# A change to a kernel

A Trainium2 kernel in raw Bass for eight cores. Each change is traced through the code before it is run; then its result is given, and at the end why.

## The inputs

From the reference program:

~~~python
D_MODEL = 2048
BATCH = 1
SEQ = 512
DEPTH = 1
HEAD_DIM = 128
N_Q_HEADS = 8
N_KV_HEADS = 2
GQA_GROUP = N_Q_HEADS // N_KV_HEADS
ATTN_WIDTH = N_Q_HEADS * HEAD_DIM
KV_WIDTH = N_KV_HEADS * HEAD_DIM
WINDOW = 128
BLOCK = 128
N_BUCKETS = 32
MAX_DISTANCE = 128
HY_WIDTH = D_MODEL - ATTN_WIDTH
HY_ORDER = 2
SHORT_CONV = 3
POS_BANDS = 16
POS_EMB = 1 + 2 * POS_BANDS
FILTER_HIDDEN = 64
FAST_DECAY_PCT = 0.3
SLOW_DECAY_PCT = 1.5
DECAY_TARGET = 1e-2
MIX_WIDTH = ATTN_WIDTH + HY_WIDTH
IN_COLS = ATTN_WIDTH + 2 * KV_WIDTH + (HY_ORDER + 1) * HY_WIDTH
NORM_GROUP = 128
N_KEYS = 128
N_EXPERTS = N_KEYS * N_KEYS
PEER_HEADS = 8
PEER_QDIM = 256
PEER_QHALF = PEER_QDIM // 2
PEER_TOPK = 16
PEER_CHUNK = 128
NEG = -1e30
kernel_name = "hymba_swa_hyena_peer_deepnorm"
_drawn_inputs = setup_inputs
def setup_inputs(seed: int = 0) -> dict:
    key = jax.random.key(seed)
    ks = iter(jax.random.split(key, 40))
    beta = (8.0 * DEPTH) ** (-0.25)
    def nrm(shape, scale):
        return jax.random.normal(next(ks), shape, jnp.float32) * scale
    L = DEPTH
    return {
        "x": nrm((BATCH, SEQ, D_MODEL), 1.0),
        "ln0_g": 1.0 + nrm((D_MODEL,), 0.02),
        "ln0_b": nrm((D_MODEL,), 0.02),
        "rel_bias": nrm((N_BUCKETS, N_Q_HEADS), 0.5),
        "w_in": nrm((L, D_MODEL, IN_COLS), D_MODEL ** -0.5),
        "sink": nrm((L, N_Q_HEADS), 0.5),
        "conv_w": nrm((L, SHORT_CONV, (HY_ORDER + 1) * HY_WIDTH), 0.6),
        "conv_b": nrm((L, (HY_ORDER + 1) * HY_WIDTH), 0.02),
        "f_w1": nrm((L, POS_EMB, FILTER_HIDDEN), POS_EMB ** -0.5),
        "f_b1": nrm((L, FILTER_HIDDEN), 0.1),
        "f_freq1": 1.0 + nrm((L, FILTER_HIDDEN), 0.1),
        "f_w2": nrm((L, FILTER_HIDDEN, FILTER_HIDDEN), FILTER_HIDDEN ** -0.5),
        "f_b2": nrm((L, FILTER_HIDDEN), 0.1),
        "f_freq2": 1.0 + nrm((L, FILTER_HIDDEN), 0.1),
        "f_w3": nrm((L, FILTER_HIDDEN, HY_ORDER * 2 * HY_WIDTH), FILTER_HIDDEN ** -0.5),
        "hy_bias": nrm((L, HY_ORDER, HY_WIDTH), 0.1),
        "mix_norm_g": 1.0 + nrm((L, MIX_WIDTH), 0.02),
        "w_out": nrm((L, MIX_WIDTH, D_MODEL), beta * MIX_WIDTH ** -0.5),
        "ln1_g": 1.0 + nrm((L, D_MODEL), 0.02),
        "ln1_b": nrm((L, D_MODEL), 0.02),
        "peer_wq": nrm((L, D_MODEL, PEER_HEADS * PEER_QDIM), D_MODEL ** -0.5),
        "peer_subkeys": nrm((L, 2, N_KEYS, PEER_QHALF), PEER_QHALF ** -0.5),
        "peer_u": nrm((L, N_EXPERTS, D_MODEL), D_MODEL ** -0.5),
        "peer_v": nrm((L, N_EXPERTS, D_MODEL), beta),
        "ln2_g": 1.0 + nrm((L, D_MODEL), 0.02),
        "ln2_b": nrm((L, D_MODEL), 0.02),
    }
def setup_inputs(seed=0):
    import zlib
    import numpy as np
    out = dict(_drawn_inputs(seed))
    spreads = {}
    factors = {'sink': 64.0, 'ln2_g': 8.071, 'ln2_b': 7.757}
    for name, (base, spread) in spreads.items():
        noise = np.random.default_rng([zlib.crc32(name.encode()), seed]).standard_normal(out[name].shape)
        drawn = base * np.exp(spread * noise) if base else spread * noise
        out[name] = __import__('jax').numpy.asarray(drawn.astype(out[name].dtype))
    for name, factor in factors.items():
        out[name] = (out[name] * factor).astype(out[name].dtype)
    return out
~~~

## The kernel

This version passes the check below. Parts that the changes do not touch are left out, as marked.

~~~python
import math
from contextlib import ExitStack
import numpy as np
import concourse.bass as bass
from concourse import mybir
F32 = mybir.dt.float32
F32R = mybir.dt.float32r
U32 = mybir.dt.uint32
ALU = mybir.AluOpType
ACT = mybir.ActivationFunctionType
AX_X = mybir.AxisListType.X
CORES = 8
P = 128
D = 2048
T = 512
KC = D // P
TT = T // P
OWN = T // CORES
OWN_AT = 128
WIN = 320
NQ, NKV = 8, 2
PAIRS_Q = NQ // 2
HY = 1024
HC = HY // P
# ... lines 25 to 27 left out
NFILT = 64
PH, TOPK, NKEYS = 8, 16, 128
PICKS = PH // 2 * TOPK
# ... lines 31 to 41 left out
UNIT = 256
UNITS = 2 * HY // UNIT
KB = 1024
class Scope(ExitStack):
    def __init__(self, nc, at, prefix="", last=False):
        super().__init__()
        self.prefix, self.last = prefix, last
        self.nc, self.at, self.base = nc, int(at), -(-nc.sbuf_base // 64) * 64
    def sb(self, name, shape, dt=F32):
        tile = self.nc.alloc_sbuf_tensor_at(self.prefix + name, shape, dt, offset=self.base + self.at)
        self.at += -(-4 * math.prod(shape[1:]) // 64) * 64
        assert self.base + self.at <= self.nc.sbuf_usable_end, name
        return tile
    def ps(self, name, shape):
        return self.enter_context(self.nc.psum_tensor(self.prefix + name, shape, F32))
    def sem(self, name):
        sem = self.enter_context(self.nc.semaphore(self.prefix + name))
        if not self.last:
            self.callback(self.nc.sync.sem_clear, sem)
        return sem
class Chain:
    def __init__(self, engine, sem):
        self.engine, self.sem, self.links = engine, sem, 0
# ... lines 65 to 68 left out
    def link(self, ins):
        self.engine.wait_ge(self.sem, self.mark(ins))
# ... lines 71 to 73 left out
class WeightSplit:
    def __init__(self, s, name, raw, raw_landed, weights, split, n_blocks):
        self.raw, self.raw_landed, self.weights, self.split, self.n = raw, raw_landed, weights, split, n_blocks
        self.places = split.shape[1]
        self.hi_ready = s.sem(f"{name}_hi_ready")
        self.lo_ready = [s.sem(f"{name}_lo_ready{i}") for i in range(2)]
        self.block_done = s.sem(f"{name}_block_done")
# ... lines 81 to 89 left out
    def high(self, act, n):
# ... lines 91 to 94 left out
        for i in (2 * n, 2 * n + 1):
            act.wait_ge(self.raw_landed[i % RAW], 16 * (i // RAW + 1))
            act.activation(self.part(i, 0), self.raw[:, i % RAW, :], ACT.Copy).then_inc(self.hi_ready, 1)
# ... lines 98 to 105 left out
class GroupNorm:
    def __init__(self, s, small, name, groups, ready):
        n = groups * OWN
        self.ready = ready
        self.squares = small.sb(f"{name}_squares", [P, n])
        self.rms = small.sb(f"{name}_rms", [P, n])
        self.eps = small.sb(f"{name}_eps", [P, 1])
        self.eps_set = s.sem(f"{name}_eps_set")
        self.mixed = s.sem(f"{name}_mixed")
        self.squared = s.sem(f"{name}_squared")
        self.summed = s.sem(f"{name}_summed")
        self.rooted = s.sem(f"{name}_rms_ready")
    def set_eps(self, dve):
        dve.memset(self.eps[:, :], 1e-6).then_inc(self.eps_set, 1)
    def square(self, act, mix, i):
# ... lines 121 to 127 left out
    def root(self, act, sums, i):
# ... lines 129 to 133 left out
        act.activation(self.rms[:, :], sums, ACT.Sqrt, bias=self.eps[:, :], scale=1.0 / P).then_inc(self.rooted, 1)
# ... lines 135 to 138 left out
class RowNorm:
    def __init__(self, s, small, name, rows):
        self.rows = rows
        self.stats = small.sb(f"{name}_stats", [P, 4, 6])
        self.mv = small.sb(f"{name}_meanvar", [P, 2])
        self.std = small.sb(f"{name}_std", [P, 1])
        self.rstd = small.sb(f"{name}_rstd", [P, 1])
        self.shift = small.sb(f"{name}_shift", [P, 1])
        self.eps = small.sb(f"{name}_eps", [P, 1])
        self.eps_set = s.sem(f"{name}_eps_set")
        self.var_ready = s.sem(f"{name}_var_ready")
        self.std_ready = s.sem(f"{name}_std_ready")
        self.ready = s.sem(f"{name}_scale_ready")
# ... lines 152 to 158 left out
    def root(self, act):
# ... lines 160 to 162 left out
        act.activation(self.std[0:n, :], self.mv[0:n, 1:2], ACT.Sqrt, bias=self.eps[0:n, :]).then_inc(self.std_ready, 1)
# ... lines 164 to 206 left out
def opening_stage(nc, early_at, prelude_at, w_at, a, xs, y_norm, consts, hidden, hidden_parts, bias, bias_landed, rcol, g_stored, w):
    with Scope(nc, early_at) as early, Scope(nc, prelude_at) as pre, Scope(nc, w_at) as s:
# ... lines 209 to 213 left out
        rows = pre.sb("bias_rows_sb", [NQ, 512])
        z = pre.sb("posT_sb", [n_pos, T])
        w1s = pre.sb("w1_sb", [n_pos, NFILT])
        w2s = pre.sb("w2_sb", [NFILT, P])
        cols = pre.sb("filter_cols", [P, 4])
        arg = pre.sb("sin_arg", [P, T])
        turns = pre.sb("sin_turns", [P, T])
        decay = s.sb("decay", [P, 2, TT, UNIT])
# ... lines 222 to 228 stand in the diff
        s.at = w_at + 4 * 2 * SLOTS * WB
        G = s.sb("spectrum_piece", [P, 2, 2, 2, UNIT])
        sums = s.sb("taps_sum_difference", [P, 2, 2, TT, UNIT])
        hy_bias_rows.append(s.sb("hy_bias_row1", [1, HY]))
        even = s.sb("even_part", [P, 2, UNIT])
        norm_row = s.sb("norm_row", [1, UNIT])
        lag0_row = s.sb("lag0_row", [1, UNIT])
        ln_cols = s.sb("norm0_cols", [P, 2, KC])
# ... lines 237 to 247 left out
        landed = s.sem("filter_net_landed")
# ... lines 249 to 252 left out
        decay_landed = [s.sem(f"decay_landed{i}") for i in range(HY // UNIT)]
# ... lines 254 to 259 left out
        w3_split = s.sem("w3_split_ready")
# ... lines 261 to 292 left out
        def tokens(t):
            return slice(t // 2 + 2 * P * (t % 2), 2 * P * (t % 2 + 1), 2)
        @block.sync
        def _(sp):
            sp.dma_start(z[:, :], a["posT"]).then_inc(landed, 16)
            sp.dma_start(w1s[:, :], a["f_w1"]).then_inc(landed, 16)
            sp.dma_start(w2s[:, :], a["f_w2"]).then_inc(landed, 16)
            sp.dma_start(cols[:, :], a["filter_cols"]).then_inc(landed, 16)
# ... lines 301 to 305 left out
            def load_w3(p):
                pairs = a["f_w3"].rearrange("f (o d c) -> f o d c", o=2, d=2)
                for half in range(2):
                    sp.dma_start(w3[half * NFILT:(half + 1) * NFILT, p % 2, :, :, :],
                                 pairs[:, :, :, p * UNIT:(p + 1) * UNIT]).then_inc(w3_landed[p], 16)
# ... lines 311 to 329 left out
            sp.dma_start(bias_rows, rows[:, :].unsqueeze(1).to_broadcast([NQ, OWN, 512])).then_inc(rows_out, 16)
            def load_bias():
                sp.wait_ge(rows_out, 16)
                for e in range(2):
                    rows_at = bass.AP(bias_rows.tensor, 255 - OWN_AT + e * OWN * 512,
                                      [[511, OWN], [2 * OWN * 512, PAIRS_Q], [1, WIN]])
                    sp.dma_start(bias[e * OWN:(e + 1) * OWN, :, :], rows_at).then_inc(bias_landed, 16)
                load_first_pieces(sp, w.raw, w.raw_landed, w.weights)
            for u in range(UNITS):
                o, c = unit(u)
                for j in range(2):
# ... lines 341 to 344 left out
                    sp.dma_start(a["spectra"][o, 2 * (c // UNIT) + j], G[:, m % 2, :, :, :]).then_inc(g_stored[m % 2], 16)
# ... lines 346 to 354 left out
        def _(pe):
            pe.wait_ge(landed, 16 * N_NET)
            for task, i in TASKS:
                if task == "hidden":
                    if i == 0:
                        pe.matmul(misc_ps[0:NFILT, :], w1s[:, :], z[:, :], start=True, stop=True).then_inc(misc_ready, 1)
                    else:
                        pe.wait_ge(sines, 1)
                        pe.matmul(misc_ps[:, :], w2s[:, :], hidden[0:NFILT, :], start=True, stop=True
                                  ).then_inc(misc_ready, 1)
                elif task == "bias":
# ... lines 366 to 368 left out
                elif task == "taps":
                    u, t = i // TT, i % TT
                    if i == 0:
                        pe.wait_ge(hidden_split, 1)
                    if t == 0:
                        pe.wait_ge(w3_split, u + 1)
                    if i >= 2:
                        pe.wait_ge(decayed, i - 1)
# ... lines 377 to 383 stand in the diff
                        pe.wait_ge(rows_sb, 1)
                        pe.wait_ge(constants_landed, 48)
                    else:
                        pe.wait_ge(norm_kept, i)
                    pe.wait_ge(abs_added, i + 1)
                    abs_sum = abs_taps[:, i % 2, 0, :]
                    pe.matmul(misc_ps[:, 0:UNIT], consts["ones"][:, :], abs_sum, start=True, stop=True)
                    for x in range(UNIT // P):
                        mm = pe.matmul(misc_ps[:, UNIT + x:UNIT + x + 1], abs_sum[:, x * P:(x + 1) * P],
# ... lines 393 to 424 left out
        def _(dve):
# ... lines 426 to 438 left out
            dve.wait_ge(landed, 16 * N_NET)
            for task, i in TASKS:
                if task == "hidden":
                    sine_argument(i)
                elif task == "hidden_parts":
                    dve.wait_ge(hidden_hi, 1)
                    low = hidden_parts[NFILT:P, :]
                    dve.tensor_tensor(low, hidden[NFILT:P, :], low.bitcast(F32), ALU.subtract).then_inc(hidden_split, 1)
                elif task == "bias":
                    dve.wait_ge(misc_ready, MISC_BIAS)
                    dve.tensor_tensor(rows[:, :], misc_ps[0:NQ, :], mask[:, :], ALU.add).then_inc(rows_sb, 1)
# ... lines 450 to 493 left out
                elif task == "combine":
# ... lines 495 to 499 left out
                    dve.tensor_tensor(G[:, i % 2, :, 1, :], even[:, :, :], odd, ALU.subtract).then_inc(combined, 1)
# ... lines 501 to 503 left out
        def _(pool):
            def low_part(n):
                t, q = n // 4, n % 4
                pool.wait_ge(hi_ready, n + 1)
                at = (slice(None), slice(4 * q, 4 * q + 4), slice(t * P, (t + 1) * P))
                pool.tensor_tensor(xs[:, 1][at], y_norm[:, n % 2, :, :], xs[:, 0][at].bitcast(F32), ALU.subtract
                                   ).then_inc(lo_ready, 1)
            for task, i in TASKS:
                if task == "w3":
                    if i % 2 == 0:
                        pool.wait_ge(w3_landed[i // 2], 32)
                    forward, backward = (w3[:, i // 2 % 2, i % 2, d, :] for d in range(2))
                    pool.tensor_tensor(w3_mix[:, i % 2, 0, :], forward, backward, ALU.add)
                    pool.tensor_tensor(w3_mix[:, i % 2, 1, :], forward, backward, ALU.subtract).then_inc(w3_mixed, 1)
# ... lines 518 to 525 stand in the diff
                    pool.wait_ge(abs_ready, 2 * u + 2)
                    pool.tensor_tensor(pairs, pairs, abs_taps[:, u % 2, 2:4, :], ALU.add).then_inc(abs_paired, 1)
                    pool.wait_ge(abs_paired, u + 1)
                    pool.tensor_tensor(abs_taps[:, u % 2, 0, :], abs_taps[:, u % 2, 0, :], abs_taps[:, u % 2, 1, :], ALU.add
                                       ).then_inc(abs_added, 1)
                elif task == "turn" and i >= 1:
# ... lines 532 to 537 left out
        def _(act):
            for task, i in TASKS:
# ... lines 540 to 543 left out
                elif task == "hidden_parts":
                    act.wait_ge(sines, 2)
                    act.activation(hidden_parts[:, :], hidden[:, :], ACT.Copy).then_inc(hidden_hi, 1)
                elif task == "w3":
                    act.wait_ge(w3_mixed, i + 1)
                    if i >= 2:
                        act.wait_ge(h_ready, TT * (i - 1))
                        act.wait_ge(w3_split, i - 1)
                    act.activation(w3_hi[:, i % 2, :, :], w3_mix[:, i % 2, :, :], ACT.Copy).then_inc(w3_hi_ready, 1)
# ... lines 553 to 559 left out
                elif task == "scale":
# ... lines 561 to 563 left out
                    act.activation(std[:, i:i + 1], mv[:, i, 1:2], ACT.Sqrt, bias=eps[:, :]).then_inc(std_ready, 1)
# ... lines 565 to 570 left out
                elif task == "combine":
# ... lines 572 to 574 left out
                    act.activation(even[:, :, :], piece_ps[:, i % 2, 0, :].rearrange("p (a c) -> p a c", a=2),
                                   ACT.Copy).then_inc(even_kept, 1)
# ... lines 577 to 606 left out
    after = {("hy", 0): [("values", 0), ("queries", 0)], ("hy", 1): [("scores", 0)], ("hy", 4): [("queries", 1)],
             ("hy", 10): [("x2_side", 0), ("attn_squares", 0)], ("hy", 11): [("attn_norm", 0)],
             ("hy", 13): [("x2_side", 1)]}
# ... lines 610 to 621 left out
def projection_stage(nc, at, w, xs, own, mixT, consts, bias, bias_landed, a, v_tok, x1_tok, x2,
                     rcol, gain, g_stored, hidden_at, bias_at, halves_at, attn_halves, conv_ahead):
    with Scope(nc, at) as s, Scope(nc, hidden_at) as dead, Scope(nc, bias_at) as after_bias, \
# ... lines 625 to 647 left out
        side = dead.sb("x2_side", [P, HC, OWN])
# ... lines 649 to 655 left out
        acc = s.ps("in_acc", [P, BANKS, 512])
# ... lines 657 to 690 left out
        ident_ready = s.sem("ident_rounded_ready")
# ... lines 692 to 721 left out
        def _(pe):
            def wide_block(n, kind, i):
# ... lines 724 to 731 left out
                for k in range(KC):
                    rows = slice(k * P, (k + 1) * P)
# ... lines 734 to 738 left out
            def own_rows(q):
                if q == 0:
                    pe.wait_ge(ident_ready, 1)
# ... lines 742 to 745 left out
            def own_block(n, kind, i):
# ... lines 747 to 755 left out
                for x in range(4):
                    k, cols = 4 * j + x, slice(x * 512, (x + 1) * 512)
                    hi, lo = w.block(n)[:, 0, cols], w.block(n)[:, 1, cols]
                    first, last = k == 0, k == 4 * n_parts - 1
# ... lines 760 to 836 left out
        def _(dve):
# ... lines 838 to 890 left out
            for task, i in TASKS:
# ... lines 892 to 897 left out
                elif task == "values":
# ... lines 899 to 901 left out
                    for g, bank in enumerate((T_ps, S_ps)):
                        dve.tensor_copy(vtok[:, g, 0:2, :].rearrange("p x c -> p (x c)"), bank[:, 0:2 * P])
                        last = dve.tensor_copy(vtok[0:OWN, g, 2, :], bank[0:OWN, 2 * P:3 * P])
# ... lines 905 to 934 left out
        def _(act):
# ... lines 936 to 939 left out
            for task, i in TASKS:
# ... lines 941 to 975 left out
                elif task == "probs":
# ... lines 977 to 980 left out
                    act.activation(probT[0:OWN, 2, :], T_ps[0:OWN, 2 * P:3 * P], ACT.Copy).then_inc(probT_ready, 1)
# ... lines 982 to 990 left out
                elif task == "attn_norm":
                    norm.root(act, T_ps[:, :], 0)
                    act.wait_ge(attn_normed, 1)
                    act.activation(mixA[:, :, 0, :], mixT[:, 0:NQ, :], ACT.Copy).then_inc(attn_hi, 1)
                elif task == "to_tokens":
# ... lines 996 to 998 left out
                    act.activation(dst[:, :, c:c + P], conv_ps[:, :].rearrange("p (t c) -> p t c", t=TT),
                                   ACT.Copy).then_inc(kept, 1)
                elif task == "x2_side":
                    act.wait_ge(x2_turned, i + 1)
                    act.activation(x2_raw[:, 4 * i:4 * i + 4, :].rearrange("p h t -> p (h t)"), S_ps[:, 0:4 * SIDE],
                                   ACT.Copy).then_inc(x2_kept, 1)
class LongConvs:
# ... lines 1006 to 1014 left out
    def __init__(self, s, work, dft, idft, G, Y, acc, z_tok, x1_tok, dft_landed, g_landed):
        self.dft, self.idft, self.G, self.Y, self.acc = dft, idft, G, Y, acc
        self.z_tok, self.x1_tok, self.dft_landed, self.g_landed = z_tok, x1_tok, dft_landed, g_landed
        self.even = work.sb("input_even", [P, 2, 2, UNIT])
        self.prod = work.sb("products", [P, 4, 2, 2, UNIT])
        self.im_part = work.sb("imaginary_part", [P, 4, 2, UNIT])
        self.idft_landed = s.sem("idft_landed")
        self.u_ready = s.sem("input_pieces_ready")
        self.even_kept = s.sem("input_even_kept")
        self.folded = s.sem("input_sums_ready")
        self.im_by_im = s.sem("imaginary_by_imaginary_ready")
        self.multiplied = s.sem("spectra_multiplied")
        self.re_ready = s.sem("real_products_ready")
        self.im_ready = s.sem("imaginary_products_ready")
        self.y_ready = s.sem("output_spectrum_ready")
        self.convolved = s.sem("convolved")
        self.gated = s.sem("convolution_gated")
# ... lines 1032 to 1071 left out
    def keep_even(self, act, m):
# ... lines 1073 to 1075 left out
        act.activation(self.even[:, m % 2, :, :], self.banks("piece", m)[:, 0:2, :], ACT.Copy).then_inc(self.even_kept, 1)
    def fold(self, dve, m):
# ... lines 1078 to 1081 left out
        dve.tensor_tensor(minus, even, minus, ALU.subtract).then_inc(self.folded, 1)
    def multiply(self, dve, m):
# ... lines 1084 to 1096 left out
        dve.tensor_tensor(prod[:, 0, :, :], prod[:, 0, :, :], F[:, 1, :, :], ALU.subtract).then_inc(self.re_ready, 1)
# ... lines 1098 to 1103 left out
    def combine(self, engine, m):
# ... lines 1105 to 1108 left out
        engine.tensor_tensor(im, im, self.im_part[:, m % 4, :, :], ALU.add).then_inc(self.im_ready, 1)
# ... lines 1110 to 1113 left out
        first, second = prod[:, :, 0, :], prod[:, :, 1, :]
        engine.tensor_tensor(self.Y[:, c, j, :, 0, :], first, second, ALU.add)
        engine.tensor_tensor(self.Y[:, c, j, :, 1, :], first, second, ALU.subtract).then_inc(self.y_ready, 1)
class Mixing:
    OUT_BANK = 2
    BACK_BANKS = (2, 6)
    def __init__(self, s, small, z_small, normed_small, convs, w, acc, mixT, x2, attn_halves, consts, gain):
        self.convs, self.w, self.acc, self.mixT, self.x2 = convs, w, acc, mixT, x2
        self.attn_halves, self.consts, self.gain = attn_halves, consts, gain
        self.z2 = z_small.sb("own_convolved", [OWN, 2, 512])
        self.mix = normed_small.sb("mix_twice", [P, HC, 2, OWN])
        self.landed = [s.sem(f"w_out_landed{k}") for k in range(HC)]
        self.back_ready = s.sem("own_back_ready")
        self.kept = s.sem("own_back_kept")
        self.turned = s.sem("own_back_turned")
        self.mix_ready = s.sem("hyena_mix_ready")
        self.norm = GroupNorm(s, small, "hyena_norm", 4, self.mix_ready)
        self.product_done = s.sem("out_rows_done")
        self.out_ready = s.sem("out_ready")
# ... lines 1133 to 1145 left out
    def keep(self, act, c):
# ... lines 1147 to 1149 left out
        act.activation(self.z2[:, c, :], self.acc[0:OWN, self.BACK_BANKS[c], :], ACT.Copy).then_inc(self.kept, 1)
# ... lines 1151 to 1178 left out
    def product(self, pe, k, quarters=range(4)):
        if k == 0:
            pe.wait_ge(self.mix_ready, 1)
        pe.wait_ge(self.landed[k], 16)
# ... lines 1183 to 1189 left out
    def last_products(self, pe):
        pe.wait_ge(self.mix_ready, 2)
        for q in range(4):
            for k in range(HC // 2, HC):
                if q == 0:
                    pe.wait_ge(self.landed[k], 16)
                mm = self.rows_product(pe, k, q)
# ... lines 1197 to 1205 stand in the diff
        self.rows_ready = s.sem("h1_rows_ready")
        self.h1_ready = s.sem("h1_ready")
        self.turned = s.sem("h1_turned")
        self.cols_landed = s.sem("norm1_cols_landed")
        self.hT_ready = s.sem("h1_turned_gained")
        self.hi_ready = s.sem("h1_turned_hi_ready")
        self.lo_ready = s.sem("h1_turned_lo_ready")
    @staticmethod
    def at(q):
        return slice(q * 512, (q + 1) * 512)
# ... lines 1216 to 1219 left out
    def vector_first(self, dve, link, between):
        for q in range(4):
            between(q)
            dve.wait_ge(self.mixing.out_ready, q + 1)
            last = self.norm.quarter(dve, q, self.mixing.out(q))
# ... lines 1225 to 1228 left out
        for q in range(4):
            dve.tensor_scalar(self.x1[:, self.at(q)], self.mixing.out(q)[0:OWN, :], self.norm.mv[0:OWN, 0:1],
                              self.norm.rstd[0:OWN, :], ALU.subtract, ALU.mult).then_inc(self.centred, 1)
    def gain(self, dve, q):
        dve.wait_ge(self.turned, q + 1)
        for x in range(4):
            k = 4 * q + x
            last = dve.tensor_scalar(self.hT[:, k, :], self.turn_bank(q)[:, x * OWN:(x + 1) * OWN],
                                     self.cols[:, 0, k:k + 1], self.cols[:, 1, k:k + 1], ALU.mult, ALU.add)
        last.then_inc(self.hT_ready, 1)
    def low(self, dve, q):
        ks = slice(4 * q, 4 * q + 4)
        dve.wait_ge(self.hi_ready, q + 1)
        dve.tensor_tensor(self.hT_split[:, ks, 1, :], self.hT[:, ks, :], self.hT_split[:, ks, 0, :].bitcast(F32),
                          ALU.subtract).then_inc(self.lo_ready, 1)
    def vector_second(self, dve):
        dve.wait_ge(self.cols_landed, 16)
        for q in range(4):
            self.gain(dve, q)
            if q >= 1:
# ... lines 1249 to 1259 stand in the diff
            pe.wait_ge(self.centred, q + 1)
            for k in range(4):
                c = (4 * q + k) * P
                mm = pe.transpose(self.turn_bank(q)[:, k * OWN:(k + 1) * OWN], self.x1[:, c:c + P],
                                  self.consts["ident"][0:OWN, 0:OWN])
# ... lines 1265 to 1276 stand in the diff
            act.wait_ge(self.rows_ready, q + 1)
            act.activation(self.h1[:, self.at(q)], self.acc[:, self.ROW_BANKS[q], :], ACT.Copy).then_inc(self.h1_ready, 1)
class Routing:
    NH = PH // 2
    def __init__(self, s, small, more, acc, mixing, second, w, w_raw, w_hi, w_lo, consts):
        NH = self.NH
        self.acc, self.mixing, self.second, self.consts = acc, mixing, second, consts
        self.w, self.w_raw, self.w_hi, self.w_lo = w, w_raw, w_hi, w_lo
        self.S = small.sb("key_scores", [P, NH, 2, NKEYS])
        self.best = small.sb("best", [P, NH, 2, TOPK])
        self.best_i = small.sb("best_i", [P, NH, 2, TOPK], U32)
        self.best_f = small.sb("best_f", [P, NH, 2, TOPK])
        self.cand = small.sb("candidates", [P, TOPK * TOPK])
        self.top = small.sb("top", [P, NH, TOPK])
        self.top_i = small.sb("top_i", [P, NH, TOPK], U32)
        self.part_i = small.sb("part_i", [P, 2, TOPK], U32)
        self.part_f = small.sb("part_f", [P, 2, TOPK])
        self.rows = small.sb("picked_rows", [P, 2, TOPK])
        self.minus_max = small.sb("minus_max", [P, NH])
        self.total = small.sb("softmax_total", [P, NH])
        self.gates = small.sb("gates", [P, PICKS])
        self.picks = small.sb("picks", [P, PICKS], U32)
        self.rows_q = more.sb("query_rows", [P, 512])
        self.q = more.sb("queries", [P, 4, OWN])
        self.keysT = more.sb("subkeysT", [P, 2, NKEYS])
        self.iota16 = more.sb("iota16", [P, TOPK])
        self.same = more.sb("same", [P, 2, TOPK, TOPK])
        self.landed = s.sem("subkeys_landed")
        self.w_landed = [s.sem(f"wq_landed{n}") for n in range(16)]
        self.split_hi = s.sem("wq_hi_ready")
        self.split_lo = [s.sem(f"wq_lo_ready{j}") for j in range(4)]
        self.kept = s.sem("query_rows_kept")
        self.used = s.sem("wq_chunks_used")
        self.q_turned = s.sem("queries_turned_ready")
        self.q_ready = s.sem("queries_ready")
        self.scored = s.sem("keys_scored")
        self.scores_kept = s.sem("scores_kept")
        self.chain = s.sem("routing_chain")
        self.topped = s.sem("softmax_max_ready")
        self.exps = s.sem("softmax_exp_ready")
        self.picked = s.sem("picks_ready")
    def load(self, sp, a):
        sp.dma_start(self.keysT[:, :, :], a["subkeysT"].rearrange("s d k -> d s k")).then_inc(self.landed, 16)
        sp.dma_start(self.iota16[:, :], a["iota16"].partition_broadcast(P)).then_inc(self.landed, 16)
    def split_high(self, act, j):
        act.wait_ge(self.w_landed[j], 16)
        act.wait_ge(self.mixing.product_done, j + 1)
        act.activation(self.w_hi[:, j, :], self.w_raw[:, j, :], ACT.Copy).then_inc(self.split_hi, 1)
# ... lines 1325 to 1328 left out
    def first_chunk(self, pe):
        pe.wait_ge(self.second.centred, 4)
        out = self.acc[:, Mixing.OUT_BANK, :]
        for j in range(4):
            pe.wait_ge(self.split_lo[j], 1)
            pe.wait_ge(self.second.lo_ready, j + 1)
# ... lines 1335 to 1348 left out
    def tensor(self, pe):
        acc = self.acc
        for g in range(self.NH):
            if g >= 1:
                pe.wait_ge(self.second.h1_ready, min(g, 3) if g < 3 else 4)
# ... lines 1354 to 1363 left out
            if g == 0:
                pe.wait_ge(self.landed, 32)
# ... lines 1366 to 1375 left out
    def scalar(self, act):
        acc = self.acc
        for g in range(self.NH):
# ... lines 1379 to 1382 left out
            act.activation(self.rows_q[0:n, :], acc[0:n, Mixing.OUT_BANK + g, :], ACT.Copy).then_inc(self.kept, 1)
# ... lines 1384 to 1386 left out
            act.activation(self.q[:, :, :].rearrange("p b t -> p (b t)"), acc[:, 6 + g % 2, 0:4 * OWN], ACT.Copy
                           ).then_inc(self.q_ready, 1)
            act.wait_ge(self.scored, g + 1)
            act.activation(self.S[:, g, :, :].rearrange("p s k -> p (s k)"), acc[:, g % 2, 0:2 * NKEYS], ACT.Copy
                           ).then_inc(self.scores_kept, 1)
            if g == 0:
                self.second.keep_rows(act)
    def exponentials(self, act, g):
        act.wait_ge(self.topped, g + 1)
# ... lines 1396 to 1448 stand in the diff
        for g in range(self.NH):
            at = slice(g * TOPK, (g + 1) * TOPK)
            last = dve.tensor_scalar(self.gates[:, at], self.gates[:, at], self.total[:, g:g + 1], None, ALU.mult)
        link(last)
class Experts:
# ... lines 1454 to 1460 stand in the diff
        self.X = late.sb("last_rows", [P, D // 2])
        self.gain = late.sb("norm2_gain", [P, D // 2])
        self.bias = late.sb("norm2_bias", [P, D // 2])
        self.dots = small.sb("expert_dots", [P, PICKS])
        self.weights = small.sb("expert_weights", [P, PICKS])
        self.pair_weights = small.sb("expert_pair_weights", [P, len(self.ON_TENSOR), OWN])
        self.last_index = small.sb("last_pick_quarter", [P, 1])
        self.last_picks = small.sb("last_pick_quarters", [P, 4], U32)
        self.half_fold = small.sb("half_fold", [P, P])
        self.half_apart = small.sb("half_apart", [P, P])
        self.stats = small.sb("norm2_stats", [P, 2, 6])
        self.mv = small.sb("norm2_half_meanvar", [P, 2])
        self.both = small.sb("norm2_meanvar", [P, 3])
        self.std = small.sb("norm2_std", [P, 2])
        self.rstd = small.sb("norm2_rstd", [P, 1])
        self.eps = small.sb("norm2_eps", [P, 1])
        self.landed = [s.sem(f"rows_landed{i}") for i in range(len(ring))]
        self.used = s.sem("rows_used")
        self.gelued = s.sem("gelu_ready")
        self.begun = s.sem("sums_begun")
        self.quarters = s.sem("last_row_added")
        self.pairs_ready = s.sem("pair_weights_ready")
        self.on_tensor = s.sem("rows_used_by_tensor")
        self.quarter_landed = [s.sem(f"last_row_landed{q}") for q in range(4)]
        self.last_split = s.sem("last_picks_ready")
        self.folded = s.sem("sums_folded")
        self.params_landed = s.sem("norm2_params_landed")
        self.halves_set = s.sem("norm2_halves_set")
        self.half_ready = s.sem("norm2_half_ready")
        self.both_ready = s.sem("norm2_both_ready")
        self.var_ready = s.sem("norm2_var_ready")
        self.std_ready = s.sem("norm2_std_ready")
        self.gained = s.sem("norm2_gained")
        self.ready = s.sem("norm2_ready")
    def place(self, n):
        return self.ring[n % len(self.ring)]
    def dve_sums(self, n):
        return n - sum(n > m for m in self.ON_TENSOR)
    def gather(self, pool, a, n):
        if n >= len(self.ring):
# ... lines 1501 to 1511 stand in the diff
                                    ).then_inc(self.landed[n % len(self.ring)], 16)
            return
        pool.wait_ge(self.last_split, 1)
        quarters = table.rearrange("e (q c) -> (e q) c", q=4)
        for q in range(4):
            pool.indirect_dma_start(self.place(n)[:, q * 512:(q + 1) * 512], None, quarters,
                                    bass.IndirectOffsetOnAxis(self.last_picks[:, q:q + 1], 0)
                                    ).then_inc(self.quarter_landed[q], 16)
    def split_last(self, dve, link):
        rows = self.routing.rows
        link(dve.scalar_tensor_tensor(self.last_index[:, :], rows[:, 0, TOPK - 1:TOPK], float(NKEYS),
                                      rows[:, 1, TOPK - 1:TOPK], ALU.mult, ALU.add))
        for q in range(4):
            last = dve.tensor_scalar(self.last_picks[:, q:q + 1], self.last_index[:, :], 4.0, float(q), ALU.mult, ALU.add)
        last.then_inc(self.last_split, 1)
    def wait_rows(self, engine, n):
        engine.wait_ge(self.landed[n % len(self.ring)], 16 * (n // len(self.ring) + 1))
# ... lines 1529 to 1533 left out
    def begin_sums(self, act):
        for x in range(2):
            act.activation(self.out[:, x, :], self.h1[:, :], ACT.Copy, scale=ALPHA / 4.0).then_inc(self.begun, 1)
    def gelu(self, act, g):
        at = slice(g * TOPK, (g + 1) * TOPK)
        act.wait_ge(self.used, (g + 1) * TOPK)
        act.activation(self.weights[:, at], self.dots[:, at], ACT.Gelu).then_inc(self.gelued, 1)
    def accumulate(self, dve, link):
        dve.wait_ge(self.gelued, PICKS // TOPK)
        dve.wait_ge(self.begun, 2)
        link(dve.tensor_tensor(self.weights[:, :], self.weights[:, :], self.routing.gates[:, :], ALU.mult))
        for x, n in enumerate(self.ON_TENSOR):
            dve.tensor_scalar(self.pair_weights[:, x, :], self.consts["fold"][:, 0:OWN],
                              self.weights[:, n - PICKS:n - PICKS + 1], None, ALU.mult).then_inc(self.pairs_ready, 1)
        done = PICKS
        for n in range(PICKS, self.LAST - 1):
# ... lines 1550 to 1557 left out
            dve.scalar_tensor_tensor(sums, self.place(n)[:, :], self.weights[:, n - PICKS:n - PICKS + 1], sums,
                                     ALU.mult, ALU.add).then_inc(self.used, 1)
# ... lines 1560 to 1562 left out
        for q in range(4):
# ... lines 1564 to 1566 left out
            dve.scalar_tensor_tensor(sums, self.place(n)[:, at], self.weights[:, n - PICKS:n - PICKS + 1], sums,
                                     ALU.mult, ALU.add).then_inc(self.quarters, 1)
# ... lines 1569 to 1595 left out
    def set_halves(self, dve, link):
        ident, fold = self.consts["ident"], self.consts["fold"]
# ... lines 1598 to 1607 left out
    def vector_norm(self, dve, link):
        chunks = [slice(0, 512), slice(512, D // 2)]
        banks = [self.acc[:, Mixing.OUT_BANK + x, :] for x in range(2)]
        for x in range(2):
            dve.wait_ge(self.folded, 3 + x)
            last = dve.bn_stats(self.stats[:, x, :], banks[x])
# ... lines 1614 to 1618 left out
        dve.scalar_tensor_tensor(var, apart, apart, var, ALU.mult, ALU.add).then_inc(self.var_ready, 1)
# ... lines 1620 to 1634 left out
    def root(self, act):
        act.wait_ge(self.var_ready, 1)
        act.activation(self.std[:, 0:1], self.both[:, 1:2], ACT.Sqrt, bias=self.eps[:, :]).then_inc(self.std_ready, 1)
# ... lines 1638 to 1645 left out
def mixing_and_experts_stage(nc, at, a, v_tok, x1_tok, x2, mixT, gain, attn_halves, consts, dft, G, dft_landed,
                             g_landed, stored):
    with Scope(nc, 0, last=True) as s, ExitStack() as scopes:
        def place(name):
            return scopes.enter_context(Scope(nc, at[name]))
        acc = s.ps("mixing_acc", [P, 8, 512])
        idft = place("idft").sb("idft", [P, TT, T])
        Y = place("Y").sb("output_spectrum", [P, HY // UNIT, 2, 2, 2, UNIT])
        convs = LongConvs(s, place("work"), dft, idft, G, Y, acc, v_tok, x1_tok, dft_landed, g_landed)
        rows_late = [place("w_out").sb("w_out_rows", [P, 4, D]), place("more_w_out").sb("more_w_out_rows", [P, 2, D])]
        w_out = [rows_late[0][:, k, :] for k in range(4)] + [rows_late[1][:, k, :] for k in range(2)]
# ... lines 1657 to 1670 stand in the diff
        wq += [spare[:, :], w_out[4], w_out[5], w_out[7]]
        wq += [tile[:, i, :] for tile in (in_G, in_w_out) for i in range(tile.shape[1])]
        wq = [block.rearrange("p (x c) -> p x c", x=4) for block in wq]
        in_v = place("v").sb("wq_in_v", [P, 4, 2, 512])
        wq[8:8] = [in_v[:, :, i, :] for i in range(2)]
        wq_lo = place("Y").sb("wq_lo", [P, 4, WB], F32R)
        wq_hi = place("w_out").sb("wq_hi", [P, 4, WB], F32R)
        small = place("mixT")
        routing = Routing(s, small, place("attn_halves"), acc, mixing, second, wq, in_Y, wq_hi, wq_lo, consts)
        two = place("x1").sb("expert_rows_x1", [P, 2, D])
        three = place("more_w_out").sb("expert_rows_w_out", [P, 3, D])
        ring = [two[:, 0, :], two[:, 1, :], rows_2, rows_3, place("idft").sb("expert_rows_idft", [P, D]), spare]
        ring += [three[:, i, :] for i in range(3)]
        experts = Experts(s, place("G"), small, ring, acc, h1, routing, consts)
        chain = s.sem("late_chain")
        block = s.enter_context(nc.Block())
        @block.sync
        def _(sp):
            def load_w_out(*ks):
                for k in ks:
                    sp.dma_start(w_out[k], a["w_out"][k]).then_inc(mixing.landed[k], 16)
            def load_wq(*ns):
                for n in ns:
                    sp.dma_start(wq[n], a["peer_wq"][n].rearrange("p (x c) -> p x c", x=4)).then_inc(routing.w_landed[n], 16)
            for m in (2, 3):
                convs.load_spectrum(sp, a["spectra"], m)
            sp.dma_start(idft[:, :, :], a["idft"]).then_inc(convs.idft_landed, 16)
# ... lines 1698 to 1713 left out
            sp.wait_ge(mixing.back_ready, 2)
            load_wq(0, 1, 2, 3)
            routing.load(sp, a)
            sp.wait_ge(mixing.out_ready, 4)
            load_wq(5, 6, 7)
            sp.wait_ge(second.turned, 4)
            load_wq(10)
            sp.wait_ge(routing.used, 1)
            load_wq(12, 13, 14, 15)
            sp.wait_ge(routing.used, Routing.NH)
# ... lines 1724 to 1750 left out
        def _(act):
# ... lines 1752 to 1766 left out
            act.wait_ge(routing.used, Routing.NH)
            act.wait_ge(second.h1_ready, 4)
# ... lines 1769 to 1775 left out
        def _(dve):
# ... lines 1777 to 1792 left out
            for g, n_dots in ((0, 8), (1, 16), (2, 16), (3, 24)):
                routing.pick(dve, link, g)
                if g == 0:
                    experts.set_halves(dve, link)
                    dve.wait_ge(second.h1_ready, 4)
# ... lines 1798 to 1810 left out
def build(nc, a):
    at = {}
    with Scope(nc, 0) as s:
        consts = {name: s.sb(f"{name}_sb", [P, P]) for name in ("ident", "ones", "fold")}
# ... lines 1815 to 1823 left out
        bias = s.sb("attention_bias", [P, PAIRS_Q, WIN])
# ... lines 1825 to 1845 left out
    with Scope(nc, at["x2"]) as s:
        hidden_parts = s.sb("hidden_parts", [P, T], F32R)
# ... lines 1848 to 1851 left out
    with Scope(nc, at["dft"]) as s:
        dft = s.sb("dft", [P, TT, T])
        G = s.sb("filter_spectrum", [P, 4, 2, 2, UNIT])
    with Scope(nc, at["w"]) as s:
        in_w = s.sb("in_w_split", [P, SLOTS, 2, WB], F32R)
    with Scope(nc, 0, last=True) as whole:
# ... lines 1858 to 1905 left out
def core_tables(core):
    tokens = rotation(core)
# ... lines 1908 to 1961 left out
~~~

## The check

Each version is built for the chip and then run in the instruction-level simulator with its race detector on. The run must end, and the outputs must be finite and agree with the reference within bounds. A version can fail by a data race, a semaphore race, a deadlock, NaN or inf, wrong values, a read of memory that it has not written, or a refusal by the build. The simulator fills memory that was never written with NaN and refuses most reads of bytes that still belong to an earlier tile. The race detector takes semaphore waits and drains, with what follows from them, as order. Queue order serves between TensorE's matmuls and transposes, except in the row-tile case below; on another engine it does not order a compute instruction's write after an earlier compute instruction's read, whatever the distance. It also counts as data races, when nothing orders them, two engines on one PSUM bank and 32-partition quadrant, reads included; two matmuls from different row tiles of one tiling mode into one bank and quadrant; and two Pool instructions in which different Q7 cores both read or both write the same 16 partitions, the cores being counted from each operand's start partition. A wait on an engine's compute instruction covers its earlier compute instructions. Most reads of SBUF or PSUM bytes last written under another tensor's name are refused, padding included.

## Change 1, to the kernel above

~~~diff
--- before.py
+++ after.py
@@ -222,7 +222,7 @@
         w3 = s.sb("w3_pairs", [P, 2, 2, 2, UNIT])
         w3_mix = s.sb("w3_sum_difference", [P, 2, 2, UNIT])
         w3_hi = s.sb("w3_hi", [P, 2, 2, UNIT], F32R)
-        w3_lo = s.sb("w3_lo", [NFILT, 2, 2, UNIT], F32R)
+        w3_lo = s.sb("w3_lo", [P, 2, 2, UNIT], F32R)
         hy_bias_rows = [s.sb("hy_bias_row0", [1, HY])]
         dft = s.sb("filter_dft", [P, TT, T])
         abs_taps = s.sb("abs_taps", [P, 2, TT, UNIT])
@@ -377,7 +377,7 @@
                     out = taps_ps[:, i % 2, :]
                     pe.matmul(out, hidden_parts[:, tokens(t)], w3_hi[:, u % 2, :, :].rearrange("p d c -> p (d c)"),
                               start=True, stop=False)
-                    pe.matmul(out, hidden_parts[0:NFILT, tokens(t)], w3_lo[:, u % 2, :, :].rearrange("p d c -> p (d c)"),
+                    pe.matmul(out, hidden_parts[:, tokens(t)], w3_lo[:, u % 2, :, :].rearrange("p d c -> p (d c)"),
                               start=False, stop=True).then_inc(h_ready, 1)
                 elif task == "norms":
                     if i == 0:
@@ -518,8 +518,8 @@
                     pool.wait_ge(w3_hi_ready, i + 1)
                     if i >= 2:
                         pool.wait_ge(h_ready, TT * (i - 1))
-                    pool.tensor_tensor(w3_lo[:, i % 2, :, :], w3_mix[0:NFILT, i % 2, :, :],
-                                       w3_hi[0:NFILT, i % 2, :, :].bitcast(F32), ALU.subtract).then_inc(w3_split, 1)
+                    pool.tensor_tensor(w3_lo[:, i % 2, :, :], w3_mix[:, i % 2, :, :],
+                                       w3_hi[:, i % 2, :, :].bitcast(F32), ALU.subtract).then_inc(w3_split, 1)
                 elif task == "abs" and i % 2 == 1:
                     u = i // 2
                     pairs = abs_taps[:, u % 2, 0:2, :]
@@ -1197,9 +1197,13 @@
             mm.then_inc(self.out_ready, 1)
 class SecondNorm:
     ROW_BANKS = (3, 4, 5, 7)
-    def __init__(self, s, small, mixing, acc, x1, h1, hT, hT_split, consts):
+    def __init__(self, s, small, z_small, mixing, acc, x1, h1, hT, parts, consts):
+        self.parts, self.hT_split = parts, parts[:, :, 0:2, :]
+        self.ident = z_small.sb("ident_parts", [P, P], F32R)
+        self.ident_ready = s.sem("ident_parts_ready")
+        self.swapped = s.sem("h1_parts_swapped")
         self.mixing, self.acc, self.x1, self.h1 = mixing, acc, x1, h1
-        self.hT, self.hT_split, self.consts = hT, hT_split, consts
+        self.hT, self.consts = hT, consts
         self.cols = small.sb("norm1_cols", [P, 2, KC])
         self.norm = RowNorm(s, small, "norm1", P)
         self.centred = s.sem("norm1_centred")
@@ -1249,11 +1253,13 @@
                 self.low(dve, q - 1)
         self.low(dve, 3)
     def scalar(self, act):
+        act.activation(self.ident[:, :], self.consts["ident"][:, :], ACT.Copy).then_inc(self.ident_ready, 1)
         self.norm.root(act)
         for q in range(4):
             ks = slice(4 * q, 4 * q + 4)
             act.wait_ge(self.hT_ready, q + 1)
             act.activation(self.hT_split[:, ks, 0, :], self.hT[:, ks, :], ACT.Copy).then_inc(self.hi_ready, 1)
+        act.activation(self.parts[:, :, 2, :], self.hT[:, :, :], ACT.Copy).then_inc(self.swapped, 1)
     def turn(self, pe):
         keep_clock(pe, self.acc[:, 1, :], self.consts["ones"], 15)
         for q in range(4):
@@ -1265,12 +1271,15 @@
             mm.then_inc(self.turned, 1)
         keep_clock(pe, self.mixing.out(3), self.consts["ones"], 5)
     def rows(self, pe):
+        pe.wait_ge(self.ident_ready, 1)
+        pe.wait_ge(self.swapped, 1)
         for q in range(4):
             for x in range(4):
                 k = 4 * q + x
                 out = self.acc[:, self.ROW_BANKS[q], x * P:(x + 1) * P]
-                pe.transpose(out[0:OWN, :], self.hT[:, k, :], self.consts["ident"][:, :])
-                mm = pe.matmul(out[OWN:P, :], self.hT[:, k, :], self.consts["ident"][:, :], start=True, stop=True)
+                for y in range(2):
+                    mm = pe.matmul(out, self.parts[:, k, y:y + 2, :].rearrange("p h t -> p (h t)"), self.ident[:, :],
+                                   start=y == 0, stop=y == 1)
             mm.then_inc(self.rows_ready, 1)
     def keep_rows(self, act):
         for q in range(4):
@@ -1396,53 +1405,69 @@
         act.activation(self.gates[:, g * TOPK:(g + 1) * TOPK], self.top[:, g, :], ACT.Exp,
                        bias=self.minus_max[:, g:g + 1], accum_out=self.total[:, g:g + 1]).then_inc(self.exps, 1)
     @staticmethod
-    def top16(dve, link, values, out_v, out_i):
-        n = range(len(values))
-        for x in n:
+    def best8(dve, link, values, out_v, out_i):
+        for x in range(len(values)):
             last = dve.max(out_v[x][:, 0:8], values[x])
         link(last)
-        for x in n:
-            dve.max_index(out_i[x][:, 0:8], out_v[x][:, 0:8], values[x])
-        for x in n:
+        for x in range(len(values)):
+            last = dve.max_index(out_i[x][:, 0:8], out_v[x][:, 0:8], values[x])
+        return last
+    @staticmethod
+    def next8(dve, link, values, out_v, out_i):
+        for x in range(len(values)):
             last = dve.match_replace(values[x], out_v[x][:, 0:8], values[x], LOWEST)
         link(last)
-        for x in n:
+        for x in range(len(values)):
             last = dve.max(out_v[x][:, 8:16], values[x])
         link(last)
-        for x in n:
+        for x in range(len(values)):
             last = dve.max_index(out_i[x][:, 8:16], out_v[x][:, 8:16], values[x])
         link(last)
     def pick(self, dve, link, g):
-        best, best_i, best_f, part_i, part_f, same = (self.best, self.best_i, self.best_f, self.part_i, self.part_f,
-                                                      self.same)
+        best, best_i, best_f = self.best, self.best_i, self.best_f
         square = [P, TOPK, TOPK]
         dve.wait_ge(self.scores_kept, g + 1)
-        self.top16(dve, link, [self.S[:, g, x, :] for x in range(2)], [best[:, g, x, :] for x in range(2)],
-                   [best_i[:, g, x, :] for x in range(2)])
+        sides = ([self.S[:, g, x, :] for x in range(2)], [best[:, g, x, :] for x in range(2)],
+                 [best_i[:, g, x, :] for x in range(2)])
+        self.best8(dve, link, *sides)
+        self.next8(dve, link, *sides)
         dve.tensor_copy(best_f[:, g, :, :], best_i[:, g, :, :])
         link(dve.tensor_tensor(self.cand[:, :].rearrange("p (a b) -> p a b", a=TOPK),
                                best[:, g, 0, :].unsqueeze(2).to_broadcast(square),
                                best[:, g, 1, :].unsqueeze(1).to_broadcast(square), ALU.add))
-        self.top16(dve, link, [self.cand[:, :]], [self.top[:, g, :]], [self.top_i[:, g, :]])
+        pairs = ([self.cand[:, :]], [self.top[:, g, :]], [self.top_i[:, g, :]])
+        last = self.best8(dve, link, *pairs)
+        if g == 0:
+            link(last)
+            dve.wait_ge(self.landed, 32)
+            self.expert_rows(dve, link, g, slice(0, 8))
+            self.next8(dve, link, *pairs)
+            self.expert_rows(dve, link, g, slice(8, 16))
+        else:
+            self.next8(dve, link, *pairs)
+            self.expert_rows(dve, link, g, slice(0, 16))
         dve.tensor_scalar(self.minus_max[:, g:g + 1], self.top[:, g, 0:1], -1.0, None, ALU.mult
                           ).then_inc(self.topped, 1)
-        dve.tensor_scalar(part_i[:, 0, :], self.top_i[:, g, :], 4, None, ALU.logical_shift_right)
-        link(dve.tensor_scalar(part_i[:, 1, :], self.top_i[:, g, :], TOPK - 1, None, ALU.bitwise_and))
-        link(dve.tensor_copy(part_f[:, :, :], part_i[:, :, :]))
-        if g == 0:
-            dve.wait_ge(self.landed, 32)
+    def expert_rows(self, dve, link, g, at):
+        n = at.stop - at.start
+        best_f, part_i, part_f, same = self.best_f, self.part_i, self.part_f, self.same
+        rows = [P, n, TOPK]
+        dve.tensor_scalar(part_i[:, 0, at], self.top_i[:, g, at], 4, None, ALU.logical_shift_right)
+        link(dve.tensor_scalar(part_i[:, 1, at], self.top_i[:, g, at], TOPK - 1, None, ALU.bitwise_and))
+        link(dve.tensor_copy(part_f[:, :, at], part_i[:, :, at]))
         for side in range(2):
-            last = dve.tensor_tensor(same[:, side, :, :], part_f[:, side, :].unsqueeze(2).to_broadcast(square),
-                                     self.iota16[:, :].unsqueeze(1).to_broadcast(square), ALU.is_equal)
+            last = dve.tensor_tensor(same[:, side, at, :], part_f[:, side, at].unsqueeze(2).to_broadcast(rows),
+                                     self.iota16[:, :].unsqueeze(1).to_broadcast(rows), ALU.is_equal)
         link(last)
         for side in range(2):
-            last = dve.tensor_tensor(same[:, side, :, :], same[:, side, :, :],
-                                     best_f[:, g, side, :].unsqueeze(1).to_broadcast(square), ALU.mult)
+            last = dve.tensor_tensor(same[:, side, at, :], same[:, side, at, :],
+                                     best_f[:, g, side, :].unsqueeze(1).to_broadcast(rows), ALU.mult)
         link(last)
-        link(dve.tensor_reduce(self.rows[:, :, :], same[:, :, :, :], AX_X, ALU.add))
-        dve.scalar_tensor_tensor(self.picks[:, g * TOPK:(g + 1) * TOPK], self.rows[:, 0, :], float(NKEYS),
-                                 self.rows[:, 1, :], ALU.mult, ALU.add).then_inc(self.picked, 1)
-        dve.wait_ge(self.picked, g + 1)
+        link(dve.tensor_reduce(self.rows[:, :, at], same[:, :, at, :], AX_X, ALU.add))
+        picks = self.picks[:, g * TOPK + at.start:g * TOPK + at.stop]
+        dve.scalar_tensor_tensor(picks, self.rows[:, 0, at], float(NKEYS), self.rows[:, 1, at], ALU.mult, ALU.add
+                                 ).then_inc(self.picked, n // 8)
+        dve.wait_ge(self.picked, 2 * g + at.stop // 8)
     def normalise(self, dve, link):
         dve.wait_ge(self.exps, self.NH)
         link(dve.reciprocal(self.total[:, :], self.total[:, :]))
@@ -1454,7 +1479,7 @@
     LAST = 2 * PICKS
     ONE_SUM = LAST - 5
     ON_TENSOR = (LAST - 4, LAST - 2)
-    AFTER_WQ = 5
+    AFTER_ROWS, AFTER_WQ = 4, 5
     def __init__(self, s, late, small, ring, acc, h1, routing, consts):
         self.ring, self.acc, self.h1, self.routing, self.consts = ring, acc, h1, routing, consts
         self.out = late.sb("expert_sums", [P, 2, D])
@@ -1501,11 +1526,15 @@
             before = n - len(self.ring)
             assert before not in self.ON_TENSOR
             pool.wait_ge(self.used, self.dve_sums(before) + 1)
+        elif n == self.AFTER_ROWS:
+            pool.wait_ge(self.routing.second.rows_ready, 4)
         elif n == self.AFTER_WQ:
             pool.wait_ge(self.routing.used, 2)
         table, k = (a["peer_u"], n) if n < PICKS else (a["peer_v"], n - PICKS)
-        if n < PICKS and n % TOPK == 0:
-            pool.wait_ge(self.routing.picked, n // TOPK + 1)
+        if n in (0, 8):
+            pool.wait_ge(self.routing.picked, n // 8 + 1)
+        elif n < PICKS and n % TOPK == 0:
+            pool.wait_ge(self.routing.picked, 2 * (n // TOPK + 1))
         if n < self.LAST - 1:
             pool.indirect_dma_start(self.place(n)[:, :], None, table,
                                     bass.IndirectOffsetOnAxis(self.routing.picks[:, k:k + 1], 0)
@@ -1657,14 +1686,17 @@
         w_out += [place(name).sb(f"w_out_rows_{name}", [P, D])[:, :] for name in ("x1", "dft")]
         mid = place("x1_end")
         mixing = Mixing(s, mid, mid, place("bias"), convs, w_out, acc, mixT, x2, attn_halves, consts, gain)
+        parts = place("idft").sb("h1_turned_parts", [P, KC, 3, OWN], F32R)
         late = place("work")
+        late.at = at["work"] + 4 * KB
         hT = late.sb("h1_turned", [P, KC, OWN])
-        hT_split = place("x1").sb("h1_turned_split", [P, KC, 2, OWN], F32R)
         late.at = at["work"] + 8 * KB
         h1 = late.sb("h1", [P, D])
         rows_2, rows_3, spare = (late.sb(name, [P, D]) for name in ("expert_rows_2", "expert_rows_3", "wq_in_work"))
         x1 = place("G").sb("h1_centred", [OWN, D])
-        second = SecondNorm(s, mid, mixing, acc, x1, h1, hT, hT_split, consts)
+        free = place("bias")
+        free.at = at["v"] - 5 * P
+        second = SecondNorm(s, mid, free, mixing, acc, x1, h1, hT, parts, consts)
         in_G, in_Y, in_w_out = (place(name).sb(f"wq_in_{name}", [P, n, WB])
                                 for name, n in (("G", 2), ("Y", 4), ("w_out", 4)))
         wq = [in_Y[:, i, :] for i in range(4)]
~~~

### Trace

1. The hunks in order.
 - `w3_lo` grows from 64 to 128 partitions.
 - The second taps matmul contracts over all 128 partitions.
 - Pool subtracts over 128 partitions.
 - `SecondNorm` gains `parts`, `ident_parts`, and semaphores `ident_ready` and `swapped`.
 - `scalar` adds two Copies.
 - `rows` becomes two F32R matmuls per chunk into banks 3, 4, 5, 7.
 - `top16` is cut into `best8` and `next8`. Group 0 computes picks in halves, and `picked` counts eights.
 - `gather` gets `AFTER_ROWS` at n = 4 and new `picked` counts.
 - The layout puts `parts` at `idft`, `hT` at work + 4 KiB and `ident_parts` at v − 640.

2. Does `w3_lo` read unwritten partitions? `load_w3` fills both halves of `w3`, `w3_mix` is computed on all partitions, and `w3_hi` is copied whole. `hidden_parts` holds the high part in 0:64 and the low part in 64:128, and `hidden_split` gates the PE. The new product adds hidden_lo · w3_lo, a legitimate missing term. Bytes per partition are 2·2·256·4 = 4096, as before. The reuse wait `h_ready, TT*(i-1)` stays.

3. Sizes. `parts` is 16·3·64·4 = 12288 B. `idft` is 4·512·4 = 8192 B, so `parts` runs 4096 B on. With `work` next, it covers work 0..4 KiB, `hT` (4096 B) covers 4..8 KiB, and `h1` starts at 8 KiB. That `work` follows `idft` is in left-out lines, but the 4 KiB shift of `hT` fits it exactly.

4. Who used those bytes? `input_even` is 4 KiB (work 0..4), and `products` starts at 4 KiB. ACT writes `parts` after `hT_ready`, a DVE increment following `turned` from PE. PE by then has finished the `idft` products, and its `y_ready` waits cover the combining engine's reads of `products`. DVE's reads of `input_even` precede its `hT_ready` increment. Both overlays are ordered.

5. `rows` in numbers. For y = 0 the stationary is [hi, lo], 128 columns; for y = 1 it is [lo, hi copy]. Output rows 0:64 are hi + lo and rows 64:128 are lo + hi. Start is set at y = 0 only, and the pair is adjacent, so a later x clearing the bank's bits touches only finished groups, as the Trainium skill's PSUM page describes. Both operands are F32R and 512 columns × 4 B is one bank. The values equal the old transpose up to the split's residue.

6. Who has written lo when `rows` reads it? `swapped` follows `hT_ready` 4, which DVE issues in `gain(3)`, before `low(2)` and `low(3)`. So `swapped` alone does not cover lo. `first_chunk` waits `lo_ready` up to 4 on the PE queue. The old `rows` read all of `hT` with no wait of its own, so it had to stand behind a PE wait on DVE's results, and `first_chunk` is the printed one. The call site is left out; nothing printed places `rows` earlier.

7. Could `swapped` or `ident_ready` deadlock? Both come from `scalar`, whose waits, those in `norm.root` apart, are on DVE's `hT_ready`, needing `turned`, `cols_landed` and, through `low`, the `hi_ready` of earlier quarters, which ACT has raised by then. `keep_rows` comes later on ACT, inside `routing.scalar`. No cycle appears.

8. `ident_parts` is 512 B at v − 640, ending at v − 128. `attention_bias` is 4·320·4 = 5120 B, and `mix_twice` at the same place is 8·2·64·4 = 4096 B. If v is at least 5120 B past bias, the new tile starts at 4480 or later, past `mix_twice`. What lies between bias and v is left out. The printed lines show no collision.

9. `gather` n = 4 overwrites the first 8 KiB of `parts`. Its readers are `rows`, group 0's queries, and DVE's `low`. `rows_ready` 4 covers `rows`, and `picked` 1 depends on group 0's scores. Do later groups still read the split? In the old layout slot 0 lay over `hT_split` and gather 0 waited only for `picked` 1, so a later use of the split would already have raced. `wq_hi` is also overwritten by blocks 12..15 after `used` 1, which agrees with a split for group 0 only. Later groups' `hT` lies outside the ring: `rows_2` begins at work + 16 KiB.

10. `picked` by hand: group 0 gives 1 then 2, group 1 gives 4, group 2 gives 6, group 3 gives 8. DVE waits 2g + at.stop//8: 1, 2, 4, 6, 8. Pool waits 1 at n = 0, 2 at n = 8, 4 at 16, 6 at 32, 8 at 48. All match. The increment of 2 on a compute instruction is new: the Trainium skill's overview lists compute semaphores as stepping by 1, beside 16 for DMA. Whether the builder refuses 2 is not shown; this stays an open risk.

11. Group 0's halves. `best8` is linked, then `expert_rows(0:8)` reads `top_i` 0:8 and `best_f`, whose copy precedes the linked `cand` add. It writes 0:8 slices of `part_i`, `part_f`, `same` and `rows`, each linked before its reader. `next8` then replaces values in `cand` and writes 8:16, linked, and the second half uses disjoint slices. For `sides` and g ≥ 1, `match_replace` follows `max_index` with no link; that instruction sequence and its waits are identical to `top16`, so nothing new arises there.

12. Is `minus_max` safe moved later? It reads `top`, linked in `next8`, and `topped` still increments once per group, so ACT's counts hold. `split_last` reads `rows[..., 15]`, completed by the `picked` wait.

13. Do earlier gathers stall? Pool's n = 4 waits for PE's rows, n = 5 for `used` 2, n = 8 for `picked` 2. DVE reaches `picked` 2 without any gathered row. Slots 0 and 1 at `x1` held `w_out` rows, consumed before `out_ready`, which precedes group 0. The order closes.

14. Weighing. No certain fault emerged. The riskiest new access is PE's read of the low parts in `rows`, closed by `first_chunk`'s `wait_ge(self.second.lo_ready, j + 1)`. Remaining doubts are the increment of 2 and the hidden bytes below v. The forecast is a pass.

Verdict before the run: it passes the check (chance of passing: 77 in 100).

### Result

The version passed the check.

## Why change 1 passed

A near version failed with a data race:

~~~text
RaceCondition: Single-core race (core 0)
READ(top_4085) without proper synchronization with prior op WRITE(top_4085) which is DVE instruction #609, but this READ is only synchronized with DVE instructions through #598.
Prior Instruction I-5250 : DVE Max out=[dt.float32@top_4085_set+8:[[64, 128], [1, 8]]] in=[dt.float32@candidates_4084_set:[[256, 128], [1, 256]]]  update:S[late_chain]++1
[cut]
~~~

From that version to this one:

~~~diff
--- before.py
+++ after.py
@@ -1438,6 +1438,4 @@
         pairs = ([self.cand[:, :]], [self.top[:, g, :]], [self.top_i[:, g, :]])
         last = self.best8(dve, link, *pairs)
-        dve.tensor_scalar(self.minus_max[:, g:g + 1], self.top[:, g, 0:1], -1.0, None, ALU.mult
-                          ).then_inc(self.topped, 1)
         if g == 0:
             link(last)
@@ -1449,4 +1447,6 @@
             self.next8(dve, link, *pairs)
             self.expert_rows(dve, link, g, slice(0, 16))
+        dve.tensor_scalar(self.minus_max[:, g:g + 1], self.top[:, g, 0:1], -1.0, None, ALU.mult
+                          ).then_inc(self.topped, 1)
     def expert_rows(self, dve, link, g, at):
         n = at.stop - at.start
~~~

The place most easily broken is `topped`. `exponentials` waits `act.wait_ge(self.topped, g + 1)` and then reads all 16 columns of `self.top[:, g, :]`, although `minus_max` itself needs only column 0.

After the split, `best8` has completed columns 0:8 alone; columns 8:16 come from `dve.max(out_v[x][:, 8:16], values[x])` in `next8`. Here `topped` is incremented after both branches, and each has run `next8`, whose `link(last)` after that Max makes DVE wait for it. The increment therefore covers both halves.

The near version issued the `minus_max` instruction with `.then_inc(self.topped, 1)` between `best8` and `next8`. The message fits: the prior write is a DVE Max to `top_4085_set+8`, eight elements, instruction #609, while the read is synchronized only through #598. The reader is cut off, but the numbers identify the increment it waited for. If the near version's `minus_max` in group 0 is #598, the nine DVE instructions of `expert_rows(0:8)` are #599 to #607, `match_replace` is #608 and the second Max is #609. A reader synchronized only through #598 is one that waits for `topped`, and the printed one is ACT's Exp in `exponentials`. The group is 0: `top` has 16 columns per group, so offset 8 is columns 8:16 of group 0.

The deciding rule comes from the code and the message: an increment covers DVE instructions up to its own, not the later Max.

On a chip. No chip run of this version is shown, and a pass in the simulator leaves that open.

The trace in hindsight. The forecast was right, but the decisive hazard was only brushed in step 12, which asks about `minus_max` and ACT's counts, not about the 16 columns ACT reads.

Step 12 is false in "It reads `top`, linked in `next8`": the operand is `top[:, g, 0:1]`, written and linked in `best8`. What `next8` completes is 8:16, which ACT needs.

Step 13 is false in "Slots 0 and 1 at `x1` held `w_out` rows": `w_out_rows_x1` is `[P, D]`, 8 KiB, so it lies under slot 0 alone. What slot 1 covered is not shown by that tile.

Steps 3, 4, 6, 7, 8 and 9 rest partly on left-out lines: the order of the regions, the `y_ready` waits, the call of `rows`, the waits in `norm.root`, the space below v, and the reads of later groups.

The pass settles, for builder and simulator, step 10's increment of 2 and the accesses doubted in steps 6 and 8. The near version's fault is absent here.

To carry over. When a top-k routine is split into halves, check for each semaphore incremented between or after them which columns its waiter reads, not only which column the incrementing instruction reads.
